# A change to a kernel

A Trainium2 kernel in Tile. Each change is traced through the code before it is run; then its result is given, and at the end why.

## The inputs

From the reference program:

~~~python
D_MODEL = 1024
BATCH = 1
SEQ = 1024
DEPTH = 2
N_MIXERS = 2
N_LRU = (DEPTH + 1) // 2
N_FOX = DEPTH // 2
D_RNN = D_MODEL
LRU_BLOCKS = 16
LRU_BLOCK_DIM = D_RNN // LRU_BLOCKS
CONV_WIDTH = 4
LRU_C = 8.0
N_HEADS = 16
HEAD_DIM = D_MODEL // N_HEADS
Q_BLOCK = 128
D_FF = 4 * D_MODEL
EPS = 1e-6
NEG_INF = -1e30
kernel_name = "hawk_fox_interleaved_trunk"
_drawn_inputs = setup_inputs
def setup_inputs(seed: int = 0) -> dict:
    key = jax.random.key(seed)
    ks = jax.random.split(key, 20)
    f32 = jnp.float32
    nrm = lambda k, shape, fan_in: jax.random.normal(k, shape, f32) * (fan_in ** -0.5)
    a0 = jax.random.uniform(ks[12], (N_LRU, D_RNN), f32, minval=0.9, maxval=0.999)
    return {
        "x": jax.random.normal(ks[0], (BATCH, SEQ, D_MODEL), f32),
        "mix_norm": 1.0 + 0.02 * jax.random.normal(ks[1], (DEPTH, D_MODEL), f32),
        "mlp_norm": 1.0 + 0.02 * jax.random.normal(ks[2], (DEPTH, D_MODEL), f32),
        "mlp_w1": nrm(ks[3], (DEPTH, D_MODEL, D_FF), D_MODEL),
        "mlp_w2": nrm(ks[4], (DEPTH, D_FF, D_MODEL), D_FF),
        "lru_w_in": nrm(ks[5], (N_LRU, D_MODEL, 2 * D_RNN), D_MODEL),
        "lru_conv_w": nrm(ks[6], (N_LRU, CONV_WIDTH, D_RNN), CONV_WIDTH),
        "lru_conv_b": 0.02 * jax.random.normal(ks[7], (N_LRU, D_RNN), f32),
        "lru_w_r": nrm(ks[8], (N_LRU, LRU_BLOCKS, LRU_BLOCK_DIM, LRU_BLOCK_DIM), LRU_BLOCK_DIM),
        "lru_b_r": 0.1 * jax.random.normal(ks[9], (N_LRU, LRU_BLOCKS, LRU_BLOCK_DIM), f32),
        "lru_w_i": nrm(ks[10], (N_LRU, LRU_BLOCKS, LRU_BLOCK_DIM, LRU_BLOCK_DIM), LRU_BLOCK_DIM),
        "lru_b_i": 0.1 * jax.random.normal(ks[11], (N_LRU, LRU_BLOCKS, LRU_BLOCK_DIM), f32),
        "lru_lambda": jnp.log(a0) - jnp.log1p(-a0),
        "lru_w_out": nrm(ks[13], (N_LRU, D_RNN, D_MODEL), D_RNN),
        "fox_w_in": nrm(ks[14], (N_FOX, D_MODEL, 3 * D_MODEL + N_HEADS), D_MODEL),
        "fox_b_f": jax.random.uniform(ks[15], (N_FOX, N_HEADS), f32, minval=1.0, maxval=6.0),
        "fox_q_gain": 1.0 + 0.02 * jax.random.normal(ks[16], (N_FOX, HEAD_DIM), f32),
        "fox_k_gain": 1.0 + 0.02 * jax.random.normal(ks[17], (N_FOX, HEAD_DIM), f32),
        "fox_w_out": nrm(ks[18], (N_FOX, D_MODEL, D_MODEL), D_MODEL),
    }
def setup_inputs(seed=0):
    import zlib
    import numpy as np
    out = dict(_drawn_inputs(seed))
    spreads = {}
    factors = {'mix_norm': 4.195,
     'lru_b_r': 5.683,
     'lru_b_i': 3.745,
     'fox_q_gain': 8.0,
     'fox_k_gain': 8.0,
     'mlp_norm': 3.873}
    for name, (base, spread) in spreads.items():
        noise = np.random.default_rng([zlib.crc32(name.encode()), seed]).standard_normal(out[name].shape)
        drawn = base * np.exp(spread * noise) if base else spread * noise
        out[name] = __import__('jax').numpy.asarray(drawn.astype(out[name].dtype))
    for name, factor in factors.items():
        out[name] = (out[name] * factor).astype(out[name].dtype)
    return out
~~~

## The kernel

This version passes the check below. Parts that the changes do not touch are left out, as marked.

~~~python
from contextlib import ExitStack, contextmanager
import concourse.bass as bass
import concourse.tile as tile
from concourse import mybir
from concourse.masks import make_identity
from concourse._compat import with_exitstack
F32 = mybir.dt.float32
F32R = mybir.dt.float32r
AF = mybir.ActivationFunctionType
ALU = mybir.AluOpType
PSUM = bass.MemoryType.PSUM
DRAM = bass.MemoryType.DRAM
P = 128
# ... lines 14 to 17 left out
def tile_trunk(
    ctx: ExitStack,
# ... lines 20 to 25 left out
    lru_w_in: bass.AP,
    lru_conv_w: bass.AP,
    lru_conv_b: bass.AP,
    lru_w_r: bass.AP,
    lru_b_r: bass.AP,
    lru_w_i: bass.AP,
# ... lines 32 to 40 left out
):
    nc = tc.nc
    S = x.shape[1]
    D = x.shape[2]
    FF = mlp_w1.shape[2]
    NH = fox_b_f.shape[1]
    HD = D // NH
    HPT = P // HD
    KT = D // P
    TT = S // P
    H = S // 2
    HB = H // P
    NCH = FF // D
    HALVES = (slice(0, H), slice(H, S))
    const = ctx.enter_context(tc.tile_pool(name="const", bufs=1))
    dram = ctx.enter_context(tc.tile_pool(name="dram", bufs=1, space=DRAM))
# ... lines 57 to 77 stand in the diff
    ones_h = const.tile([P, P], F32R, name="ones_h")
    pcol = const.tile([P, 2 * P], F32, name="pcol")
    sp8 = const.tile([P, 2, KT], F32, name="sp8")
    eps = const.tile([P, 1], F32, name="eps")
    nc.gpsimd.memset(eps, EPS)
    rho = const.tile([P, S], F32, name="rho")
    unit = const.tile([P, 1], F32, name="unit")
    nc.gpsimd.memset(unit, 1.0)
    x_sp = dram.tile([KT, P, S], F32, name="x_sp")
    o_sp = dram.tile([KT, P, S], F32, name="o_sp")
    c_sp = dram.tile([NH, 6, S], F32, name="c_sp")
    def split_w(raw):
        wh = now["w"].tile([P, KT, P], F32R, tag="wh", name="wh", bufs=2)
        wl = now["w"].tile([P, KT, P], F32R, tag="wl", name="wl", bufs=2)
        nc.scalar.copy(wh, raw)
        nc.gpsimd.tensor_tensor(wl, raw, wh.bitcast(F32), ALU.subtract)
        return wh, wl
    def load_w(w2d, r0, c0):
        raw = now["w"].tile([P, KT, P], F32, tag="raw", name="raw", bufs=2)
        nc.sync.dma_start(
            raw, w2d[r0:r0 + D, c0:c0 + P].rearrange("(k p) n -> p k n", p=P)
        )
        return split_w(raw)
    def project(ps, w, acts, hf):
        wh, wl = w
        sl = HALVES[hf]
        n = len(acts)
        for k, (xh, xl) in enumerate(acts):
            nc.tensor.matmul(ps, wh[:, k, :], xh[:, sl], start=k == 0, stop=False)
            nc.tensor.matmul(ps, wl[:, k, :], xh[:, sl], start=False, stop=False)
            nc.tensor.matmul(ps, wh[:, k, :], xl[:, sl], start=False, stop=k == n - 1)
    def split_to(hi, lo, src):
        nc.scalar.copy(hi, src)
        nc.vector.tensor_tensor(lo, src, hi.bitcast(F32), ALU.subtract)
    def pair_tiles(pool, tag):
        return [
            (
                pool.tile([P, S], F32R, tag=f"{tag}h{k}", name=f"{tag}h{k}"),
                pool.tile([P, S], F32R, tag=f"{tag}l{k}", name=f"{tag}l{k}"),
            )
            for k in range(KT)
# ... lines 119 to 125 left out
    def sumsq_add(ssq, src, first, hf, tmp):
        acc = ssq[:, HALVES[hf]]
        if first:
            nc.scalar.activation(acc, src, AF.Square)
        else:
            sq = tmp("sq")
            nc.scalar.activation(sq, src, AF.Square)
            nc.gpsimd.tensor_tensor(acc, acc, sq, ALU.add)
    def rsqrt(dst, v, bias, tmp, table):
        t = tmp("rs")
        with tc.issue_after(table):
            nc.scalar.activation(t, v, AF.Ln, bias=bias)
            nc.scalar.activation(dst, t, AF.Exp, scale=-0.5)
        t = tmp("rs")
        nc.scalar.activation(t, dst, AF.Square)
        nc.vector.scalar_tensor_tensor(t, v, bias, t, ALU.add, ALU.mult)
        nc.vector.tensor_scalar(t, t, -0.5, 1.5, ALU.mult, ALU.add)
        nc.vector.tensor_tensor(dst, dst, t, ALU.mult)
# ... lines 144 to 147 left out
    def mean_bcast(sq, ones, tmp, tag="mn"):
        sh = tmp("sh", F32R)
        sl = tmp("sl", F32R)
        split_to(sh, sl, sq)
        ps = bank(tag)
        nc.tensor.matmul(ps, ones, sh, start=True, stop=False)
        nc.tensor.matmul(ps, ones, sl, start=False, stop=True)
        return ps
    def norm_rho(ssq, hf, tmp, tag="mn"):
        sl = HALVES[hf]
        ps = mean_bcast(ssq[:, sl], ones_d, tmp, tag)
        rsqrt(rho[:, sl], ps, eps, tmp, ln_exp_table().ins)
    def temps(pool, share={}, **bufs):
        def tmp(name, dt=F32):
            tag = share.get(name, name)
            return pool.tile([P, H], dt, tag=tag, name=f"t_{name}", bufs=bufs.get(tag, 1))
        return tmp
    cols = {}
# ... lines 166 to 172 stand in the diff
        tmp = temps(st, sq=2)
        xt = []
        def load_x(hf):
            for t in range(hf * HB, (hf + 1) * HB):
                xt.append(st.tile([P, D], F32, name=f"xt{t}"))
                nc.sync.dma_start(xt[t], x[0, t * P:(t + 1) * P, :])
        prows = []
        for i in range(2):
            prows.append(st.tile([P, P], F32, name=f"prow{i}"))
            nc.vector.memset(prows[i], 0.0)
        n_rows = [0, 0]
        def rows(i, name, *aps):
            cols[name] = i * P + n_rows[i]
            c0 = 0
            for ap in aps:
                n, w = ap.shape
# ... lines 189 to 191 left out
        def to_columns(i):
            ps = bank("mn")
            nc.tensor.transpose(ps[:, :P], prows[i], ident)
            nc.vector.tensor_copy(pcol[:, i * P:(i + 1) * P], ps[:, :P])
        def col(name, k=0):
            c = cols[name] + k
            return pcol[:, c:c + 1]
        rows(0, "mix", mix_norm.rearrange("l (k p) -> (l k) p", p=P))
        load_x(0)
        to_columns(0)
        first_w = [load_w(lru_w_in[0], 0, c0) for c0 in (D, 0)]
        load_x(1)
        rows(1, "mlp", mlp_norm.rearrange("l (k p) -> (l k) p", p=P))
        rows(1, "cw", lru_conv_w[0].rearrange("j (k p) -> (j k) p", p=P))
        rows(1, "cb", lru_conv_b[0].rearrange("(k p) -> k p", p=P))
        rows(1, "br", lru_b_r[0].rearrange("(k j) d -> k (j d)", j=HPT))
        rows(1, "bi", lru_b_i[0].rearrange("(k j) d -> k (j d)", j=HPT))
# ... lines 209 to 211 left out
        cst = st.tile([P, 2, P], F32, name="cst")
        nc.vector.memset(cst[:, 0, :], 1.0 / D)
# ... lines 214 to 219 left out
        def lru_rates():
# ... lines 221 to 224 left out
            s4 = st.tile([P, KT], F32, name="s4")
            nc.vector.scalar_tensor_tensor(s1, lam, -1.0, lam, ALU.mult, ALU.min)
            nc.scalar.activation(s1, s1, AF.Sigmoid)
            nc.vector.tensor_scalar(s2, s1, -1.0, 2.0, ALU.mult, ALU.add)
            nc.vector.reciprocal(s2, s2)
            nc.vector.tensor_tensor(s2, s2, s1, ALU.mult)
            nc.vector.tensor_tensor(s3, s2, s2, ALU.mult)
            n_terms = 10
            nc.vector.memset(s4, 2.0 / (2 * n_terms - 1))
            for j in range(n_terms - 2, -1, -1):
                nc.vector.tensor_tensor(s4, s4, s3, ALU.mult)
                nc.vector.tensor_scalar(s4, s4, 1.0, 2.0 / (2 * j + 1), ALU.mult, ALU.add)
            nc.vector.tensor_tensor(s4, s4, s2, ALU.mult)
            nc.vector.tensor_scalar(s1, lam, -1.0, 0.0, ALU.mult, ALU.max)
            nc.vector.tensor_tensor(s4, s4, s1, ALU.add)
            nc.vector.tensor_scalar(sp8[:, 0, :], s4, 8.0, None, ALU.mult)
            nc.vector.tensor_scalar(sp8[:, 1, :], s4, -8.0, None, ALU.mult)
        ssq = st.tile([P, S], F32, name="ssq")
        for hf in range(2):
            sl = HALVES[hf]
            xk = []
            for k in range(KT):
                ps = bank(("tp", "sc", "pv", "tp", "sc")[k % 5])
# ... lines 248 to 252 left out
                gain_split(acts[k], ps, col("mix", k), sl)
                xk.append(st.tile([P, H], F32, tag="xk", name="xk", bufs=2 * KT))
                nc.vector.tensor_copy(xk[k], ps)
                sumsq_add(ssq, xk[k], k == 0, hf, tmp)
                nc.sync.dma_start(x_sp[k][:, sl], xk[k])
            norm_rho(ssq, hf, tmp)
            if hf == 0:
                to_columns(1)
                lru_rates()
        for v, r0 in ((1.0, 0), (-1.0, 4)):
            rows_v = st.tile([NH, 2, S], F32, tag="pm", name="pm", bufs=2)
            nc.gpsimd.memset(rows_v, v)
            nc.scalar.dma_start(c_sp[:, r0:r0 + 2], rows_v)
# ... lines 266 to 276 stand in the diff
            nc.vector.tensor_tensor(t, a, b, ALU.subtract)
            return t
        yield "p1", x11
        yield "p2", x21
        t1 = made(x12, x11)
        yield "p5", t1
        t2 = made(x22, t1)
        yield "p6", t2
# ... lines 285 to 301 stand in the diff
            if p == "p6":
                a21, a22, a11 = raw(21, u), raw(22, u), raw(11, u)
                s1 = total("s1", a21, a22, ALU.add)
                s2 = total("s2", s1, a11, ALU.subtract)
                kept[u] = s1, s2, total("s3", a11, a21, ALU.subtract)
                return s2
            if p in ("p5", "p7"):
                return kept[u][0 if p == "p5" else 2]
            if p == "p3":
                a12 = raw(12, u)
                nc.vector.tensor_tensor(a12, a12, kept[u][1], ALU.subtract)
                return a12
            return raw({"p1": 11, "p2": 12, "p4": 22}[p], u)
# ... lines 315 to 321 stand in the diff
                banks[p] = new_banks(("p1", "p2", "p5").index(p))
            else:
                banks[p] = banks["p5" if p == "p3" else "p1"]
# ... lines 325 to 333 stand in the diff
                    for q in range(nd):
                        c = (ii * nd + q) * P
                        wh, wl = w[:, 0, c:c + P], w[:, 1, c:c + P]
                        ps = banks[p][q]
                        go = dict(skip_group_check=not fresh)
                        nc.tensor.matmul(ps, wh, x[:, 0], start=fresh and i == 0, stop=False, **go)
                        nc.tensor.matmul(ps, wl, x[:, 0], start=False, stop=False, **go)
# ... lines 341 to 390 stand in the diff
                    nh, kh = blk // 10 - 1, blk % 10 - 1
                    r, c = (kh * NP + 2 * u) * P, (4 * g + 2 * nh) * P
                    return w1[r:r + 2 * P, c:c + 2 * P].rearrange("(i p) n -> p i n", p=P)
                def store(p, q, t):
                    nc.sync.dma_start(hid[2 * g + q][PRODUCTS.index(p)], t)
                def hidden(key, q, c, hf):
                    t = hp.tile([P, H], F32, tag="h", name="h", bufs=8)
                    nc.vector.scalar_tensor_tensor(
                        t, c, 0.0, rho[:, HALVES[hf]], ALU.max, ALU.mult
# ... lines 400 to 402 left out
                def evict(p, q, ps):
                    if p in ("p1", "p6", "p5"):
                        held[p, q] = t = hp.tile([P, H], F32, tag="cp", name="cp", bufs=6)
# ... lines 406 to 408 left out
                        hidden(21, q, ps, 0)
                    else:
                        t = held[{"p2": "p1", "p7": "p5", "p3": "p6"}[p], q]
                        nc.vector.tensor_tensor(t, ps, t, ALU.add)
                        hidden({"p2": 11, "p7": 22, "p3": 12}[p], q, t, p != "p2")
                    if p == "p4":
# ... lines 415 to 429 stand in the diff
                    nh, kh = blk // 10 - 1, blk % 10 - 1
                    j = NP * ch + u
# ... lines 432 to 441 stand in the diff
                        "p4": ((1, 0, True),),
                    }[p]:
                        d = q + n * NP
                        xd = xs[d][:, HALVES[hf]]
# ... lines 446 to 453 stand in the diff
            def tmp(name, dt=F32):
                return lp.tile([P, S], dt, tag=name, name=f"l_{name}", bufs=1 + (name == "g"))
            graws = []
# ... lines 457 to 508 stand in the diff
                a2 = tmp("a2")
                nc.scalar.activation(a2, rg, AF.Square)
                nc.vector.scalar_tensor_tensor(th, a2, 1.0, th, ALU.add, ALU.mult)
                nc.scalar.activation(th, th, AF.Sqrt)
                nc.gpsimd.tensor_tensor(ig, ig, xc, ALU.mult)
                nc.vector.tensor_tensor(ig, ig, th, ALU.mult)
                hs = tmp("hs")
# ... lines 516 to 522 stand in the diff
    def operands():
        now["a"] = a_st.enter_context(scope("a1", "right"))
        acts2.extend(pair_tiles(now["a"], "a"))
    def fin0(p, d, hf, xd, tmp):
        sl = HALVES[hf]
        gain_split(acts2[d], xd, col("mix", KT + d), sl)
# ... lines 529 to 541 stand in the diff
        mask = fp.tile([P, H], F32, name="mask")
        nc.gpsimd.memset(mask, 0.0)
        nc.gpsimd.affine_select(
            out=mask[:, H - P:], in_=mask[:, H - P:], compare_op=ALU.is_ge, fill=NEG,
            base=0, pattern=[[-1, P]], channel_multiplier=1,
        )
        gqk = fp.tile([P, 1], F32, name="gqk")
        nc.vector.tensor_copy(gqk, col("qkg"))
        nc.vector.tensor_scalar(gqk[:HD], gqk[:HD], HD ** -0.5, None, ALU.mult)
        table = ln_exp_table().ins
        def head_norm(ps, gain, hf):
            n = tmp("hn")
            nc.vector.tensor_tensor(n, ps, rho[:, HALVES[hf]], ALU.mult)
# ... lines 555 to 558 left out
            rsqrt(f, pm, eps, tmp, table)
            nc.vector.scalar_tensor_tensor(n, n, gain, f, ALU.mult, ALU.mult)
            return n
        def query_key(h):
            raw = now["w"].tile([P, KT, P], F32, tag="raw", name="raw", bufs=2)
            for j in range(2):
                c0 = j * D + h * HD
                nc.sync.dma_start(
                    raw[:, :, j * HD:(j + 1) * HD],
                    fox_w_in[0][:, c0:c0 + HD].rearrange("(k p) n -> p k n", p=P),
                )
            w = split_w(raw)
            q1, q2, k1, k2 = (
                fp.tile([np_, S], F32R, tag=n, name=n, bufs=3)
                for n, np_ in (("q1", P), ("q2", HD + 4), ("k1", P), ("k2", HD + 4))
            )
            def half(hf):
                sl = HALVES[hf]
                ps = bank("pj")
                project(ps, w, acts2, hf)
                n = head_norm(ps, gqk, hf)
                nc.scalar.copy(q1[:HD, sl], n[:HD])
                nc.vector.tensor_tensor(
                    q2[:HD, sl], n[:HD], q1[:HD, sl].bitcast(F32), ALU.subtract
                )
                nc.scalar.copy(k1[HD:, sl], n[HD:])
                nc.vector.tensor_tensor(
                    k1[:HD, sl], n[HD:], k1[HD:, sl].bitcast(F32), ALU.subtract
                )
                nc.sync.dma_start(q1[HD:, sl].bitcast(F32), q1[:HD, sl].bitcast(F32))
                nc.sync.dma_start(k2[:HD, sl].bitcast(F32), k1[HD:, sl].bitcast(F32))
            return (q1, q2, k1, k2), half
        def values(p):
            w = load_w(fox_w_in[0], 0, 2 * D + p * P)
            V = [fp.tile([P, TT, 2, HD], F32R, tag="v", name="v", bufs=4) for j in range(HPT)]
            def half(hf):
# ... lines 595 to 604 left out
                src = pt.rearrange("p (b j d) -> p b j d", b=HB, j=HPT)
# ... lines 606 to 609 left out
        def softmax_rows(head, i):
# ... lines 611 to 616 left out
            for c0, c1 in zip(cuts, cuts[1:]):
# ... lines 618 to 620 left out
                ks = slice(c0, c0 + nn)
# ... lines 622 to 657 left out
        def weigh_values(po, V, pt, b2, first, last):
            for n, bo in enumerate((1, 0)):
                vb = V[:, 2 * b2 + bo].rearrange("p a d -> p (a d)")
                for m, src in enumerate(pt):
                    nc.tensor.matmul(
                        po[:, :2 * P], vb, src[:, n].rearrange("p u q -> p (u q)"),
                        start=first and n == 0 and m == 0, stop=last and n == 1 and m == 1,
                    )
        def put_out(h, g, po):
            lo = fp.tile([HD, 2 * P], F32, tag="lo", name="lo", bufs=2)
            nc.scalar.copy(lo, po[HD:, :2 * P])
            o = fp.tile([HD, 2 * P], F32, tag="o", name="o", bufs=2)
            nc.vector.tensor_tensor(o, po[:HD, :2 * P], lo, ALU.add)
            nc.sync.dma_start(
                o_sp[h // HPT, (h % HPT) * HD:(h % HPT + 1) * HD, g * 2 * P:(g + 1) * 2 * P], o
            )
        os_ = pair_tiles(now["a"], "a")
        def load_out(p):
            for sl in HALVES:
                o = tmp("hn")
                nc.sync.dma_start(o, o_sp[p][:, sl])
                split_to(os_[p][0][:, sl], os_[p][1][:, sl], o)
        heads, vals = {}, {}
        halves = {}
        def decay_rows(h):
            _, q2, _, k2 = heads[h]
            nc.sync.dma_start(q2[HD:, :].bitcast(F32), c_sp[h, 2:6])
            nc.sync.dma_start(k2[HD:, :].bitcast(F32), c_sp[h, 0:4])
        def decay():
            raw = now["w"].tile([P, KT, P], F32, tag="raw", name="raw", bufs=2)
            nc.vector.memset(raw, 0.0)
            nc.sync.dma_start(
                raw[:, :, :NH], fox_w_in[0][:, 3 * D:].rearrange("(k p) n -> p k n", p=P)
            )
            Q = 32
            w = now["w"].tile([P, KT, P], F32R, tag="wh", name="wf", bufs=2)
            nc.scalar.copy(w, raw)
            nc.gpsimd.tensor_tensor(
                w[:, :, Q:Q + NH], raw[:, :, :NH], w[:, :, :NH].bitcast(F32), ALU.subtract
            )
# ... lines 698 to 704 stand in the diff
                    for m in range(2):
                        nc.tensor.matmul(
                            ps, w[:, k, :], a2[m][:, sl],
                            start=k == 0 and m == 0, stop=k == KT - 1 and m == 1,
                        )
                nc.scalar.copy(z[:, sl], ps[Q:Q + NH])
                nc.vector.tensor_tensor(z[:, sl], ps[:NH], z[:, sl], ALU.add)
            nc.vector.tensor_tensor(z, z, rho[:NH], ALU.mult)
            nc.vector.tensor_scalar(z, z, 1.0, col("bf")[:NH], ALU.mult, ALU.add)
            lf = row("lf")[:NH]
            nc.vector.scalar_tensor_tensor(lf, z, -1.0, z, ALU.mult, ALU.min)
            sig = nc.scalar.activation(lf, lf, AF.Sigmoid)
            with tc.issue_after(sig.ins):
                nc.scalar.activation(lf, lf, AF.Ln, scale=-1.0, bias=1.0)
            t = ln_exp_table().ins
            nc.vector.scalar_tensor_tensor(z, z, 0.0, lf, ALU.min, ALU.add)
            nc.vector.tensor_tensor_scan(
                lf, unit[:NH].to_broadcast([NH, S]), z, 0.0, ALU.mult, ALU.add
            )
            chi, clo = row("chi", F32R)[:NH], row("clo", F32R)[:NH]
            split_to(chi, clo, lf)
            nc.sync.dma_start(c_sp[:, 2], chi.bitcast(F32))
            nc.sync.dma_start(c_sp[:, 3], clo.bitcast(F32))
            return t
        def prepare(h, step):
            if h >= NH:
                return
            if step == 0:
                heads[h], halves["qk"] = query_key(h)
                if h > 1:
                    decay_rows(h)
            if step < 2:
                halves["qk"](step)
            else:
                p, hf = divmod(h + 1, HPT)
                if p < NH // HPT:
                    if hf == 0:
                        vals[p], halves["v"] = values(p)
                    halves["v"](hf)
        groups = [(h, g) for h in range(NH) for g in range(TT // 2)]
        rows_of = {}
        def scores(i):
            if i < len(groups):
                h, g = groups[i]
                rows_of[i] = [softmax_rows(heads[h], 2 * g + u) for u in range(2)]
        waiting = None
        def finish(w):
            if w is not None:
                h, g, b2, po, pt = w
# ... lines 754 to 765 stand in the diff
        scores(0)
        for i, (h, g) in enumerate(groups):
            for step in range(3):
                if g == PREP_AT[step] and (h > 0 or step == 2):
                    prepare(h + 1, step)
            if h == NH - 1 and g == 1:
                for p in range(KT - 1):
                    load_out(p)
            scores(i + 1)
            Es = rows_of.pop(i)
            po = bank("pv")
            for b2 in range(g + 1):
                pt = transpose_rows(Es, b2, b2 == g)
                finish(waiting)
# ... lines 780 to 785 stand in the diff
        late.append((d, hf, xd))
        if p not in ("p3", "p4"):
# ... lines 788 to 794 stand in the diff
            nc.scalar.copy(y, ps)
            nc.sync.dma_start(
                out[0, HALVES[hf], d * P:(d + 1) * P].rearrange("(b p) n -> p b n", p=P),
                y.rearrange("p (b n) -> p b n", b=HB),
            )
    mlp(1, units, fin1, lambda: None, lambda tmp: None)
_INS = [
    "x", "mix_norm", "mlp_norm", "mlp_w1", "mlp_w2", "lru_w_in", "lru_conv_w", "lru_conv_b",
    "lru_w_r", "lru_b_r", "lru_w_i", "lru_b_i", "lru_lambda", "lru_w_out", "fox_w_in",
    "fox_b_f", "fox_q_gain", "fox_k_gain", "fox_w_out",
]
def kernel(**inputs):
# ... lines 807 to 813 left out
    for name in _INS:
        a = _np.ascontiguousarray(inputs[name])
        arrays[f"in_{name}_dram"] = a
        args.append(
            nc.dram_tensor(
                f"in_{name}_dram", a.shape, _mybir.dt.from_np(a.dtype), kind="ExternalInput"
            ).ap()
        )
    shape = tuple(inputs["x"].shape)
    args.append(nc.dram_tensor("out_0_dram", shape, F32, kind="ExternalOutput").ap())
# ... lines 824 to 827 left out
~~~

## The check

Each version is built for the chip and then run in the instruction-level simulator with its race detector on. The run must end, and the outputs must be finite and agree with the reference within bounds. A version can fail by a data race, a semaphore race, a deadlock, NaN or inf, wrong values, a read of memory that it has not written, or a refusal by the build. The simulator fills memory that was never written with NaN and refuses most reads of bytes that still belong to an earlier tile. Tile gives a tile its slot at its first write; tiles of one tag take their slots in the order in which the code first writes them, while other ready work may be reordered; a deadlock over slots is found when the kernel is built. The race detector takes semaphore waits and drains, with what follows from them, as order. Queue order serves between TensorE's matmuls and transposes, except in the row-tile case below; on another engine it does not order a compute instruction's write after an earlier compute instruction's read, whatever the distance. It also counts as data races, when nothing orders them, two engines on one PSUM bank and 32-partition quadrant, reads included; two matmuls from different row tiles of one tiling mode into one bank and quadrant; and two Pool instructions in which different Q7 cores both read or both write the same 16 partitions, the cores being counted from each operand's start partition. A wait on an engine's compute instruction covers its earlier compute instructions. Most reads of SBUF or PSUM bytes last written under another tensor's name are refused, padding included.

## Change 1, to the kernel above

~~~diff
--- before.py
+++ after.py
@@ -57,21 +57,19 @@
     def scope(name, side=None):
         return tc.tile_pool(name=name, bufs=1, side=side, reuse_waits="tile")
     now = {}
+    psum = ctx.enter_context(tc.tile_pool(name="psum", bufs=1, space=PSUM))
+    BANKS = {"pj": (0, 1), "sc": (2, 3), "tp": (4, 5), "mn": (6,), "pv": (7,),
+             "out": (0, 1, 2, 3, 6, 7, 4, 5)}
+    taken = {}
+    def bank(tag):
+        if isinstance(tag, str):
+            n = taken[tag] = taken.get(tag, -1) + 1
+            tag = BANKS[tag][n % len(BANKS[tag])]
+        return psum.tile([P, H], F32, tag=f"b{tag}", name=f"ps_b{tag}", bufs=1)
     @contextmanager
-    def stage(name, **banks):
-        with ExitStack() as st:
-            pool = tc.tile_pool(name=f"ps_{name}", bufs=1, space=PSUM, reuse_waits="tile")
-            saved = dict(now)
-            now.update(psum=st.enter_context(pool), banks=banks)
-            now.update(w=st.enter_context(scope(f"w_{name}")))
+    def weights(name):
+        with scope(f"w_{name}") as now["w"]:
             yield
-        now.clear()
-        now.update(saved)
-    PLAIN = {"pj": 2, "sc": 2, "tp": 2, "mn": 1, "pv": 1}
-    def bank(tag):
-        return now["psum"].tile(
-            [P, H], F32, tag=tag, name=f"ps_{tag}", bufs=now["banks"].get(tag, 1)
-        )
     ident = const.tile([P, P], F32, name="ident")
     make_identity(nc, ident)
     ones_d = const.tile([P, P], F32R, name="ones_d")
@@ -166,7 +164,7 @@
     nc.scalar.preload_act_table_set("natural_log_exp_and_others")
     ops_st = ctx.enter_context(ExitStack())
     first_st = ctx.enter_context(ExitStack())
-    first_st.enter_context(stage("first", **PLAIN))
+    first_st.enter_context(weights("first"))
     apool = first_st.enter_context(scope("a0"))
     acts = pair_tiles(apool, "a")
     with scope("start") as st:
@@ -266,11 +264,20 @@
     PRODUCTS = ("p1", "p2", "p6", "p5", "p7", "p3", "p4")
     NP = KT // 2
     turn, sets = [0], [0]
-    def split_unit(pool, tag, bufs, src, sub=None):
-        hl = pool.tile([P, 2, H], F32R, tag=tag, name=tag, bufs=bufs)
+    def split_unit(pool, tag, bufs, src, sub=None, hl=None):
+        if hl is None:
+            hl = pool.tile([P, 2, H], F32R, tag=tag, name=tag, bufs=bufs)
         nc.scalar.copy(hl[:, 0], src)
         (sub or nc.vector).tensor_tensor(hl[:, 1], src, hl[:, 0].bitcast(F32), ALU.subtract)
         return hl
+    def raw_unit(src):
+        t = now["w"].tile([P, H], F32, tag="raw", name="wraw", bufs=6)
+        nc.sync.dma_start(t.rearrange("p (i n) -> p i n", n=src.shape[2]), src)
+        return t
+    def weight_unit(src):
+        turn[0] += 1
+        eng = nc.gpsimd if turn[0] % 7 in (0, 2, 4, 6) else nc.vector
+        return split_unit(now["w"], "whl", 5, src, eng)
     def operand_sums(tile, x11, x12, x21, x22):
         def made(a, b):
             t = tile()
@@ -285,17 +292,14 @@
         yield "p7", made(x22, x12)
         yield "p3", x22
         yield "p4", made(x21, t2)
-    def strassen(nd, load, right, evict, n_raw, n_hl, n_s):
-        wp = now["w"]
+    def strassen(nd, load, right, evict, sp, n_s, behind=None):
         ni = 4 // nd
         nu = NP // ni
         kept = {}
         def raw(blk, u):
-            t = wp.tile([P, H], F32, tag="raw", name="wraw", bufs=n_raw)
-            nc.sync.dma_start(t.rearrange("p (i n) -> p i n", i=ni), load(blk, u))
-            return t
+            return raw_unit(load(blk, u))
         def total(tag, a, b, op):
-            t = wp.tile([P, H], F32, tag=tag, name=tag, bufs=n_s)
+            t = sp.tile([P, H], F32, tag=tag, name=tag, bufs=n_s)
             nc.vector.tensor_tensor(t, a, b, op)
             return t
         def left(p, u):
@@ -315,7 +319,7 @@
         def new_banks(n):
             n_sets = 8 // nd
             s = (sets[0] + min(n, n_sets - 1)) % n_sets
-            return [bank(f"g{s * nd + q}") for q in range(nd)]
+            return [bank(s * nd + q) for q in range(nd)]
         banks = {}
         for p in PRODUCTS:
             if p in ("p1", "p2", "p5"):
@@ -325,9 +329,7 @@
             fresh = p in ("p1", "p2", "p5")
             for u in range(nu):
                 src = left(p, u)
-                turn[0] += 1
-                eng = nc.gpsimd if turn[0] % 7 in (0, 2, 4, 6) else nc.vector
-                w = split_unit(wp, "whl", n_hl, src, eng)
+                w = weight_unit(src)
                 for ii in range(ni):
                     i = u * ni + ii
                     x = right(p, i)
@@ -341,50 +343,84 @@
                         nc.tensor.matmul(ps, wh, x[:, 1], start=False, stop=i == NP - 1, **go)
             for q in range(nd):
                 evict(p, q, banks[p][q])
+            if p == "p1" and behind:
+                behind()
         sets[0] += min(3, 8 // nd - 1)
     def mixer_out(name, w2d, ys, g0, close):
         tu = ops_st.enter_context(scope(f"tu_{name}"))
-        units = {p: [None] * NP for p in PRODUCTS}
+        units = {
+            p: [
+                tu.tile([P, 2, H], F32R, name=f"u{p}{i}") if i < NP - 1 or p == "p1" else None
+                for i in range(NP)
+            ]
+            for p in PRODUCTS
+        }
         ssq = rho
-        def prepare(pool, tp, i, xs):
-            b = {}
-            for (a, hf), xd in xs.items():
-                b[a, hf] = tp.tile([P, H], F32, tag="b", name="b", bufs=4)
-                nc.scalar.activation(
-                    b[a, hf], xd, AF.Identity, scale=col("mlp", g0 + i + a * NP)
-                )
-            new = lambda: tp.tile([P, H], F32, tag="t", name="t", bufs=3)
-            for p, src in operand_sums(new, b[0, 0], b[0, 1], b[1, 0], b[1, 1]):
-                units[p][i] = split_unit(pool, f"u{p}{i}", 1, src)
-        with scope(f"tp_{name}", "right") as tp:
-            tmp = temps(tp, {"sh": "b", "sl": "b", "rs": "t"}, b=4, t=3)
-            with stage(name, **PLAIN):
-                for i in range(NP):
-                    xs = {}
-                    for a in range(2):
-                        d = i + a * NP
-                        w = load_w(w2d, 0, d * P)
-                        for hf in range(2):
-                            sl = HALVES[hf]
-                            xd = tp.tile([P, H], F32, tag="x", name="x", bufs=4)
-                            nc.sync.dma_start(xd, x_sp[d][:, sl])
-                            ps = bank(("pj", "sc")[hf])
-                            project(ps, w, ys, hf)
-                            nc.vector.tensor_tensor(xd, ps, xd, ALU.add)
-                            nc.sync.dma_start(x_sp[d][:, sl], xd)
-                            sumsq_add(ssq, xd, d == 0, hf, tmp)
-                            xs[a, hf] = xd
-                    if i < NP - 1:
-                        prepare(tu, tp, i, xs)
+        order = [i + a * NP for i in range(NP) for a in range(2)]
+        ND = 3
+        with scope(f"tp_{name}") as tp:
+            tmp = temps(tp)
+            xs, begun, last = {}, {}, None
+            def prepare(i):
+                for (a, hf), xd in xs.items():
+                    nc.scalar.activation(
+                        xd, xd, AF.Identity, scale=col("mlp", g0 + i + a * NP)
+                    )
+                new = lambda: tp.tile([P, H], F32, tag="t", name="t", bufs=3)
+                for p, src in operand_sums(new, xs[0, 0], xs[0, 1], xs[1, 0], xs[1, 1]):
+                    if units[p][i] is None:
+                        units[p][i] = last.tile([P, 2, H], F32R, name=f"u{p}{i}")
+                    split_unit(None, None, None, src, hl=units[p][i])
+            def begin(d):
+                ws = []
+                for u in range(2):
+                    r = u * NP * P
+                    ws.append(weight_unit(raw_unit(
+                        w2d[r:r + NP * P, d * P:(d + 1) * P].rearrange("(k p) n -> p k n", p=P)
+                    )))
+                ps = [bank("out") for hf in range(2)]
+                begun[d] = ws, ps
                 for hf in range(2):
-                    norm_rho(ssq, hf, tmp)
-            prepare(ops_st.enter_context(scope(f"tv_{name}")), tp, NP - 1, xs)
-        close()
+                    out_part(d, hf, range(KT - 1))
+            def out_part(d, hf, ks):
+                ws, ps = begun[d]
+                for k in ks:
+                    w, c = ws[k // NP], k % NP * P
+                    wh, wl = w[:, 0, c:c + P], w[:, 1, c:c + P]
+                    yh, yl = (y[:, HALVES[hf]] for y in ys[k])
+                    nc.tensor.matmul(ps[hf], wh, yh, start=k == 0, stop=False)
+                    nc.tensor.matmul(ps[hf], wl, yh, start=False, stop=False)
+                    nc.tensor.matmul(ps[hf], wh, yl, start=False, stop=k == KT - 1)
+            for d in order[:ND]:
+                begin(d)
+            for n, d in enumerate(order):
+                if n >= ND:
+                    begin(d)
+                a, i = divmod(d, NP)
+                for hf in range(2):
+                    sl = HALVES[hf]
+                    xd = tp.tile([P, H], F32, tag="x", name="x", bufs=4)
+                    nc.sync.dma_start(xd, x_sp[d][:, sl])
+                    out_part(d, hf, [KT - 1])
+                    nc.vector.tensor_tensor(xd, begun[d][1][hf], xd, ALU.add)
+                    nc.sync.dma_start(x_sp[d][:, sl], xd)
+                    sumsq_add(ssq, xd, d == 0, hf, tmp)
+                    xs[a, hf] = xd
+                if n % 2:
+                    if i == NP - 1:
+                        close()
+                        last = ops_st.enter_context(scope(f"tv_{name}", "right"))
+                    prepare(i)
         return units
     hid = [dram.tile([7, P, H], F32, name=f"hid{j}") for j in range(FF // (2 * P))]
     def mlp(layer, units, final, between, after):
         w1, w2 = mlp_w1[layer], mlp_w2[layer]
-        with stage(f"m1{layer}"), scope(f"h{layer}") as hp:
+        with scope(f"s{layer}") as sp, scope(f"h{layer}") as hp:
+            sets[0] = 1
+            def norm():
+                for hf in range(2):
+                    norm_rho(rho, hf, lambda n, dt=F32: hp.tile(
+                        [P, H], dt, tag="t", name=f"t_{n}", bufs=6), hf)
             for g in range(FF // (4 * P)):
                 held, h = {}, {}
                 def load(blk, u):
@@ -415,15 +451,15 @@
                         new = lambda: hp.tile([P, H], F32, tag="t", name="t", bufs=6)
                         for o, src in operand_sums(new, *(h[k, q] for k in (11, 12, 21, 22))):
                             store(o, q, src)
-                strassen(2, load, lambda p, i: units[p][i], evict, 6, 5, 2)
+                strassen(2, load, lambda p, i: units[p][i], evict, sp, 2, None if g else norm)
         ops_st.close()
         between()
-        with stage(f"m2{layer}"), scope(f"x{layer}") as xp:
-            xs = []
-            for d in range(KT):
-                xd = xp.tile([P, S], F32, name=f"x{d}")
-                nc.sync.dma_start(xd, x_sp[d])
-                xs.append(xd)
+        with scope(f"t{layer}") as tp, scope(f"x{layer}") as xp, scope(f"q{layer}") as sp2:
+            xs = [xp.tile([P, S], F32, name=f"x{d}") for d in range(KT)]
+            sets[0] = 0
+            def load_x(n, hf):
+                for d in range(n * NP, (n + 1) * NP):
+                    nc.sync.dma_start(xs[d][:, HALVES[hf]], x_sp[d][:, HALVES[hf]])
             tmp = temps(xp, {"sh": "sq", "sl": "sq", "rs": "sq"}, sq=3)
             for ch in range(NCH):
                 def load(blk, u):
@@ -432,10 +468,12 @@
                     r = (4 * (j // 2) + 2 * kh + j % 2) * P
                     return w2[r:r + P, nh * H:(nh + 1) * H].rearrange("(i p) n -> p i n", p=P)
                 def right(p, i):
-                    t = now["w"].tile([P, H], F32, tag="traw", name="traw", bufs=6)
+                    t = tp.tile([P, H], F32, tag="traw", name="traw", bufs=6)
                     nc.sync.dma_start(t, hid[NP * ch + i][PRODUCTS.index(p)])
-                    return split_unit(now["w"], "thl", 6, t)
+                    return split_unit(tp, "thl", 6, t)
                 def evict(p, q, ps):
+                    if ch == q == 0 and p in ("p1", "p2", "p6", "p7"):
+                        load_x(*{"p1": (0, 0), "p2": (0, 1), "p6": (1, 1), "p7": (1, 0)}[p])
                     for n, hf, done in {
                         "p1": ((0, 0, False),), "p2": ((0, 0, True),), "p6": ((0, 1, False),),
                         "p5": ((1, 1, False),), "p7": ((1, 1, True),), "p3": ((0, 1, True),),
@@ -446,8 +484,9 @@
                         nc.vector.tensor_tensor(xd, ps, xd, ALU.add)
                         if done and ch == NCH - 1:
                             final(p, d, hf, xd, tmp)
-                strassen(4, load, right, evict, 7, 6, 4)
-            after(tmp)
+                    if p == "p3" and q == 3 and ch == NCH - 1:
+                        after(tmp)
+                strassen(4, load, right, evict, sp2, 4)
     with ExitStack() as ys_st:
         ys = pair_tiles(ys_st.enter_context(scope("ys", "right")), "b")
         with scope("lru") as lp:
@@ -457,52 +496,15 @@
             for i in range(2):
                 graws.append(lp.tile([P, 2, P], F32, name=f"graw{i}"))
                 nc.gpsimd.memset(graws[i], 0.0)
-            for c in range(KT):
-                wx = load_w(lru_w_in[0], 0, D + c * P) if c else first_w[0]
-                graw = graws[c % 2]
-                for gi, gw in enumerate((lru_w_r, lru_w_i)):
-                    for j in range(HPT):
-                        js = slice(j * HD, (j + 1) * HD)
-                        nc.sync.dma_start(graw[js, gi, js], gw[0, c * HPT + j])
-                wg = load_w(lru_w_in[0], 0, c * P) if c else first_w[1]
-                gh = lp.tile([P, 2, P], F32R, tag="gh", name="gh", bufs=2)
-                gl = lp.tile([P, 2, P], F32R, tag="gl", name="gl", bufs=1)
-                split_to(gh, gl, graw)
-                xp = lp.tile([P, 3 + S], F32, tag="xp", name="xp", bufs=1)
-                nc.gpsimd.memset(xp[:, 0:3], 0.0)
-                for hf in range(2):
-                    ps = bank("pj")
-                    project(ps, wx, acts, hf)
-                    nc.vector.tensor_tensor(
-                        xp[:, 3 + hf * H:3 + (hf + 1) * H], ps, rho[:, HALVES[hf]], ALU.mult
-                    )
-                g = tmp("g")
-                for hf in range(2):
-                    ps = bank("sc")
-                    project(ps, wg, acts, hf)
-                    nc.vector.tensor_tensor(g[:, HALVES[hf]], ps, rho[:, HALVES[hf]], ALU.mult)
-                nc.scalar.activation(g, g, AF.Gelu_apprx_tanh)
-                xc = tmp("xc")
-                nc.vector.tensor_scalar(
-                    xc, xp[:, 0:S], col("cw", c), col("cb", c), ALU.mult, ALU.add
-                )
-                for j in range(1, 4):
-                    nc.vector.scalar_tensor_tensor(
-                        xc, xp[:, j:j + S], col("cw", j * KT + c), xc, ALU.mult, ALU.add
-                    )
-                xch, xcl = tmp("xch", F32R), tmp("xcl", F32R)
-                split_to(xch, xcl, xc)
-                gates = []
-                for gi, bias in enumerate(("br", "bi")):
-                    gt = tmp(bias)
+            def gates(c, xc, xch, xcl, g, gh, gl):
+                rg, ig = (tmp(bias) for bias in ("br", "bi"))
+                for gi, (gt, bias) in enumerate(((rg, "br"), (ig, "bi"))):
                     for sl in HALVES:
                         ps = bank("tp")
                         nc.tensor.matmul(ps, gh[:, gi, :], xch[:, sl], start=True, stop=False)
                         nc.tensor.matmul(ps, gl[:, gi, :], xch[:, sl], start=False, stop=False)
                         nc.tensor.matmul(ps, gh[:, gi, :], xcl[:, sl], start=False, stop=True)
                         nc.scalar.activation(gt[:, sl], ps, AF.Sigmoid, bias=col(bias, c))
-                    gates.append(gt)
-                rg, ig = gates
                 th = tmp("th")
                 nc.scalar.activation(th, rg, AF.Tanh, scale=sp8[:, 0, c:c + 1])
                 nc.scalar.activation(rg, rg, AF.Exp, scale=sp8[:, 1, c:c + 1])
@@ -516,7 +518,49 @@
                 nc.vector.tensor_tensor_scan(hs, rg, ig, 0.0, ALU.mult, ALU.add)
                 nc.vector.tensor_tensor(g, g, hs, ALU.mult)
                 split_to(ys[c][0], ys[c][1], g)
+            conv = None
+            for c in range(KT):
+                wx = load_w(lru_w_in[0], 0, D + c * P) if c else first_w[0]
+                graw = graws[c % 2]
+                for gi, gw in enumerate((lru_w_r, lru_w_i)):
+                    for j in range(HPT):
+                        js = slice(j * HD, (j + 1) * HD)
+                        nc.sync.dma_start(graw[js, gi, js], gw[0, c * HPT + j])
+                wg = load_w(lru_w_in[0], 0, c * P) if c else first_w[1]
+                xp = lp.tile([P, 3 + S], F32, tag="xp", name="xp", bufs=1)
+                nc.gpsimd.memset(xp[:, 0:3], 0.0)
+                for hf in range(2):
+                    ps = bank("pj")
+                    project(ps, wx, acts, hf)
+                    nc.vector.tensor_tensor(
+                        xp[:, 3 + hf * H:3 + (hf + 1) * H], ps, rho[:, HALVES[hf]], ALU.mult
+                    )
+                if conv:
+                    gates(*conv)
+                gh = lp.tile([P, 2, P], F32R, tag="gh", name="gh", bufs=2)
+                gl = lp.tile([P, 2, P], F32R, tag="gl", name="gl", bufs=1)
+                split_to(gh, gl, graw)
+                xc = tmp("xc")
+                nc.vector.tensor_scalar(
+                    xc, xp[:, 0:S], col("cw", c), col("cb", c), ALU.mult, ALU.add
+                )
+                for j in range(1, 4):
+                    nc.vector.scalar_tensor_tensor(
+                        xc, xp[:, j:j + S], col("cw", j * KT + c), xc, ALU.mult, ALU.add
+                    )
+                xch, xcl = tmp("xch", F32R), tmp("xcl", F32R)
+                split_to(xch, xcl, xc)
+                g = tmp("g")
+                for hf in range(2):
+                    ps = bank("sc")
+                    project(ps, wg, acts, hf)
+                    nc.vector.tensor_tensor(g[:, HALVES[hf]], ps, rho[:, HALVES[hf]], ALU.mult)
+                nc.scalar.activation(g, g, AF.Gelu_apprx_tanh)
+                conv = c, xc, xch, xcl, g, gh, gl
+            gates(*conv)
         first_st.close()
+        mw_st = ctx.enter_context(ExitStack())
+        mw_st.enter_context(weights("m0"))
         units = mixer_out("b0", lru_w_out[0], ys, 0, ys_st.close)
     a_st = ctx.enter_context(ExitStack())
     acts2, begun = [], set()
@@ -529,13 +573,11 @@
         sumsq_add(rho, xd, hf not in begun, hf, tmp)
         begun.add(hf)
         nc.sync.dma_start(x_sp[d][:, sl], xd)
-    def rho0(tmp):
-        for hf in range(2):
-            norm_rho(rho, hf, tmp, f"g{(sets[0] + 1) % 2 * 4 + hf}")
-    mlp(0, units, fin0, operands, rho0)
+    mlp(0, units, fin0, operands, lambda tmp: norm_rho(rho, 1, tmp, 2))
+    mw_st.close()
     PT_BUFS = 3
     PREP_AT = (0, 1, 3)
-    with stage("fox", **PLAIN), scope("fox") as fp:
+    with weights("fox"), scope("fox") as fp:
         tmp = temps(fp, {"rs": "sh", "hf": "sl"}, hn=2, sq=2, sh=2)
         zero = fp.tile([P, 1], F32, name="zero")
         nc.gpsimd.memset(zero, 0.0)
@@ -698,7 +740,9 @@
             def row(name, dt=F32):
                 return fp.tile([P, S], dt, tag="E", name=name, bufs=4)
             z = row("z")[:NH]
-            for hf in range(2):
+            for hf in (1, 0):
+                if hf == 0:
+                    norm_rho(rho, 0, tmp)
                 sl = HALVES[hf]
                 ps = bank("pj")
                 for k, a2 in enumerate(acts2):
@@ -754,12 +798,13 @@
                 weigh_values(po, vals[h // HPT][h % HPT], pt, b2, b2 == 0, b2 == g)
                 if b2 == g:
                     put_out(h, g, po)
-        for hf in range(2):
-            prepare(0, hf)
+        heads[0], first_qk = query_key(0)
         vals[0], first_v = values(0)
-        for hf in range(2):
-            first_v(hf)
+        first_qk(1)
+        first_v(1)
         table = decay()
+        first_qk(0)
+        first_v(0)
         for hf in range(2):
             prepare(1, hf)
             decay_rows(hf)
@@ -780,6 +825,7 @@
                 waiting = (h, g, b2, po, pt)
         finish(waiting)
         load_out(KT - 1)
+    mw_st.enter_context(weights("m1"))
     units = mixer_out("b1", fox_w_out[0], os_, KT, a_st.close)
     late = []
     def fin1(p, d, hf, xd, tmp):
@@ -788,7 +834,7 @@
             return
         while late:
             d, hf, xd = late.pop(0)
-            ps = bank(f"g{(sets[0] + 1) % 2 * 4 + d % 4}")
+            ps = bank(d % 4)
             for b in range(HB):
                 nc.tensor.transpose(ps[:, b * P:(b + 1) * P], xd[:, b * P:(b + 1) * P], ident)
             y = tmp("sq")
~~~

### Trace

1. Hunks in diff order.
   - PSUM: the per-stage pools go; one pool `psum` has tags b0 to b7, bufs=1, with `bank` rotating through `BANKS`. `weights(name)` now opens only the weight pool.
   - `split_unit` gains `hl`. `raw_unit` (tag raw, 6 bufs) and `weight_unit` (tag whl, 5 bufs) are new.
   - `strassen` takes `sp` for its sums and a `behind` hook after p1.
   - `mixer_out`: unit tiles are named up front, `begin` runs three output tiles ahead, `xd` is scaled in place, and `tv` sits on the right.
   - `mlp`: the norm runs behind p1 on banks 0 and 1; `x_sp` is loaded in quarters; `after` runs at the last p3.
   - LRU: `gates` of column c-1 runs after the x projection of column c.
   - Layer 0 norms half 1 only; `decay` goes over halves (1, 0) and norms half 0 in between.
   - Fox start: `query_key(0)`, `values(0)`, half 1 of both, `decay()`, half 0 of both.
   - `fin1` takes `bank(d % 4)`.

2. PSUM size. Eight tags of [128, 512] fp32 are 8 x 2048 = 16384 B per partition, which is all eight banks. The Trainium skill's PSUM page gives exactly eight banks of 2 KiB, so this fits.

3. LRU pipeline. xc, xch, xcl and gl have one buffer each. At c=0 nothing is pending. At c=1, `gates(*conv)` reads column 0's set before `gh`, `gl` and `xc` are made again; the final `gates(*conv)` reads column 7's. `g` and `gh` have two buffers. `xp` of c-1 is read only by the convolution of c-1, written earlier in the code. No slot is needed by a later write that precedes its reader.

4. Does `begin` run out of whl slots? d=0, 4, 1 make six tiles against five slots. The sixth needs the first half-weight of d=0, whose readers are k=0..3 inside `begin(0)`. Only k=7, on `ws[1]`, stays open. At n=3 the second halves of the earlier three are already used. Banks run 0,1 / 2,3 / 6,7, then 4,5; n=4 returns to 0,1 after their adds. Closed.

5. Mixer space in bytes. const: 512 x 3 + 1024 + 64 + 32 + 4096 + 32 = 6784. Weights: 6 x 2048 + 5 x 4096 = 32768. tu: 22 units x 4096 = 90112. tp: x 8192, t 6144, sq 2048, so 16384. ys: 65536. The sum is 211584, under about 208 KiB. `tv` (24576) opens only after `close()` at n=7, past the last k=7 matmuls. m2 of layer 0: 6784 + 32768 + 36864 + 38912 + 24576 + 65536 = 205440, which also fits.

6. Units and in-place scaling. `units[p][3]` is None except for p1, and `last` is set before `prepare(3)`. The activation on `xd` follows its store and its square in code, and Tile tracks those reads. `raw_unit` receives last dims 128, 256 or 512, so i is 4, 2 or 1, each filling 512.

7. m1 banks: sets=1 with nd=2 gives p1 on 2,3, p2 on 4,5 and p5 on 6,7. The norm's 0 and 1 are free, and `rho` is normed before p2's `hidden`. The printed part of p1's evict only makes the held copy.

8. m2 loads: p1 loads (0,0), p2 (0,1), p6 (1,1) and p7 (1,0). The consumers are p1, p6, p5 and p4, in that order, so every quarter is loaded before its add. At ch=3, p1 has banks 4..7 and p5/p3 have 0..3. `after` takes bank 2 after the q=2 add. Half 1's sums end with p7 and p3, so norming half 1 there is complete. In `fin1`, bank d%4 may hold an unread p3 result, but the add that frees it waits on no transpose. Closed.

9. Fox start, weight slots. `split_w` makes `now["w"].tile(..., tag="wh", ..., bufs=2)`.
   - `query_key(0)`: wh number 1.
   - `values(0)`, through `load_w`: wh number 2.
   - `decay()`: `w = now["w"].tile([P, KT, P], F32R, tag="wh", name="wf", bufs=2)`, number 3, first written by `nc.scalar.copy(w, raw)`.
   
   Which of the first two is free by then? `first_qk(1)` reads number 1, but `first_qk(0)` reads it again in `project(ps, w, acts2, hf)`, after `decay()`. The body of the values `half` is left out in part; its weight `w` is made once outside, and `first_v(0)` must build the other half of V after `decay()`. So both slots are held past `decay()`. In the old order all four halves preceded `decay()`, so both were free.

10. Can the scheduler lift `first_qk(0)` ahead of `decay` to free number 1? Its inputs are acts2, its weights and `rho` half 0. That `rho` comes from `norm_rho(rho, 0, tmp)` inside `decay`, on bank 6, and reads nothing of `wf`, so data alone leaves this open.
    
    Its output is `ps = bank("pj")`. `decay` calls `bank("pj")` twice, for hf=1 and hf=0, so it takes one tile of b0 and one of b1 whatever the counter's parity. The next pj tile, that of `first_qk(0)`, has the tag of `decay`'s hf=1 tile. Tiles of one tag are first written in code order, so the matmuls of `first_qk(0)` follow the `decay` matmul that first writes that bank. That matmul reads `w[:, k, :]`, which is `wf`.

11. The circle: `wf` needs a wh slot; number 1 is released after `first_qk(0)`'s matmuls; those need the pj bank after `decay`'s tile; that tile's first write needs `wf`. For number 2, `first_v(0)` comes later still; its own bank line is not printed. If it uses pj it meets the same order. If it used another tag the circle might open there, which is the remaining doubt. `wl` is not made a third time and adds nothing.

12. Forecast. Space, banks, loads and the LRU shift close. The fault to be met first is the slot circle at the fox start, independent of timing and found while the kernel is scheduled: a third wh tile is requested while both earlier weights still have readers behind it. A deadlock at build is expected.

Verdict before the run: it deadlocks (chance of passing: 10 in 100).

### Result

The version deadlocked.

~~~text
DeadlockException: Deadlock detected!
Tile wf_8315 (needed by I-8316, InstTensorCopy from kernel.py::736) is waiting for a slot of tag 'wh' of pool 'w_fox' (bufs=2); all of that tag's slots are held by wh_8208, wh_8218.
Tile raw_8793 (needed by I-8794, InstDMACopy from kernel.py::95) is waiting for a slot of tag 'raw' (without tag= or offset=, a tile's tag is its name) of pool 'w_fox' (bufs=2); all of that tag's slots are held by raw_8312, raw_8476.
If the tiles on a line above must be live at the same time, raise bufs= for their tag or give some of them another tag.
  line 870, in kernel: with _tile.TileContext(nc) as tc:
~~~

## Trying a fix

Steps 9 to 11 found this: `wf_8315` is the third `wh` tile, and `wh_8208` and `wh_8218` are those of `query_key(0)` and `values(0)`. The stuck `raw_8793` follows, likely behind `decay()`'s unread `raw_8312`. `wf` needs a slot outside `wh`; the idle `E` ring costs no bytes.

~~~diff
--- before.py
+++ after.py
@@ -733,5 +733,5 @@
             )
             Q = 32
-            w = now["w"].tile([P, KT, P], F32R, tag="wh", name="wf", bufs=2)
+            w = fp.tile([P, KT, P], F32R, tag="E", name="wf", bufs=4)
             nc.scalar.copy(w, raw)
             nc.gpsimd.tensor_tensor(
~~~

`wf` takes 8 x 128 x 4 = 4096 B, the size of an `E` row, so space is unchanged. Five tiles now pass through four `E` slots before `scores(0)`: `wf`, `z`, `lf`, `chi`, `clo`. `clo` reuses the slot of `wf`, whose matmuls end before `lf` is made. The half-1 and half-0 order stays. The remaining risk is a later fault, in the second mixer or the shared PSUM banks, that the deadlock hid. Chance of passing: 82 in 100.

The patched version passed the check.

The run confirms that `wf` closes without a slot of `wh`; it was not run on a chip. The patch cures the fault for the check and keeps all of the change's order, both halves split around `decay()` included. The wait of `clo` for the slot of `wf` adds no order of its own, since `clo` waits in any case for `lf`, which needs the matmuls on `wf`. The tag `v`, with four slots of 4096 B and two tiles in use, has the size for `wf` too, but that place was not run.

## Why change 1 failed

The deciding rules are in the check's text and the code: a slot is given at first write, tiles of one tag are first written in code order, and tag `wh` has two slots. Before the change all four halves of `query_key(0)` and `values(0)` stood ahead of `decay()`, so no reader of either weight came after `wf` and a slot came free without it.

On a chip. The build stops while the instructions are being ordered, so no program exists and nothing reaches a chip.

The trace in hindsight. The forecast was right. Step 9 decided it by counting three `wh` tiles against two slots, and steps 10 and 11 closed the circle through the `pj` banks. The result settles step 11's "remaining doubt": both `wh` tiles stay held, as the message lists. Step 9 rested on a partly unprinted values `half`; the message confirms that its weight is held. Step 4's bank order holds for both mixers: `taken["out"]` persists, but each mixer takes 16 = 2 x 8 banks, so the second again starts at bank 0. Step 12's "independent of timing" also stands. The patched version leaves the banks and the order of the fox start alone and passes, so taking the third tile out of `wh` is enough to open the circle. One phrase of step 1 is inexact: "`begin` runs three output tiles ahead" holds only for the first three tiles, since from n=3 on `begin(d)` is called just before the same tile is finished. The forecast does not rest on it.

To carry over. When a change splits a weight's uses around another routine, count the tiles of the weight's tag that still have later readers when that routine makes its own, and check whether those readers are held behind it, by data or by another tag such as a PSUM bank.
